# A change to a kernel

A Trainium2 kernel in Tile. Each change is traced through the code before it is run; then its result is given, and at the end why.

## The inputs

From the reference program:

~~~python
D_MODEL = 4096
BATCH = 1
SEQ = 256
DEPTH = 1
D_MIX = D_MODEL
D_POOL = D_MIX // 4
D_ATTN = D_MIX // 2
D_SSM = D_MIX - D_POOL - D_ATTN
POOL_WINDOWS = (2, 4, 8, 16)
N_POOL_GROUPS = len(POOL_WINDOWS)
POOL_GROUP = D_POOL // N_POOL_GROUPS
HEAD_DIM = 128
N_HEADS = D_ATTN // HEAD_DIM
Q_BLOCK = 128
SSM_GROUP = 16
N_SSM_GROUPS = D_SSM // SSM_GROUP
SSM_STATE = 64
D_IN = 2 * D_POOL + 4 * D_ATTN + 2 * D_SSM
EPS = 1e-6
kernel_name = "hybrid_pool_stickbreak_s5_parallel"
_SPLIT_SIZES = (D_POOL, D_POOL, D_ATTN, D_ATTN, D_ATTN, D_ATTN, D_SSM, D_SSM)
_SPLIT_OFFSETS = tuple(int(v) for v in np.cumsum(_SPLIT_SIZES)[:-1])
_drawn_inputs = setup_inputs
def setup_inputs(seed: int = 0) -> dict:
    key = jax.random.key(seed)
    ks = jax.random.split(key, 20)
    f32 = jnp.float32
    nrm = lambda k, shape, s: jax.random.normal(k, shape, f32) * s
    n_idx = jnp.arange(SSM_STATE, dtype=f32)
    return {
        "x": jax.random.normal(ks[0], (BATCH, SEQ, D_MODEL), f32),
        "ln_g": 1.0 + nrm(ks[1], (DEPTH, D_MODEL), 0.02),
        "w_in": nrm(ks[2], (DEPTH, D_MODEL, D_IN), D_MODEL ** -0.5),
        "w_pool": nrm(ks[3], (DEPTH, N_POOL_GROUPS, POOL_GROUP, POOL_GROUP), POOL_GROUP ** -0.5),
        "pool_scale": 1.0 + nrm(ks[4], (DEPTH, D_POOL), 0.1),
        "lam_re": -0.5 + nrm(ks[5], (DEPTH, N_SSM_GROUPS, SSM_STATE), 0.01),
        "lam_im": math.pi * n_idx + nrm(ks[6], (DEPTH, N_SSM_GROUPS, SSM_STATE), 0.01),
        "log_dt": jax.random.uniform(ks[7], (DEPTH, N_SSM_GROUPS), f32,
                                     math.log(1e-3), math.log(1e-1)),
        "b_re": nrm(ks[8], (DEPTH, N_SSM_GROUPS, SSM_STATE, SSM_GROUP), (2 * SSM_GROUP) ** -0.5),
        "b_im": nrm(ks[9], (DEPTH, N_SSM_GROUPS, SSM_STATE, SSM_GROUP), (2 * SSM_GROUP) ** -0.5),
        "c_re": nrm(ks[10], (DEPTH, N_SSM_GROUPS, SSM_GROUP, SSM_STATE), (2 * SSM_STATE) ** -0.5),
        "c_im": nrm(ks[11], (DEPTH, N_SSM_GROUPS, SSM_GROUP, SSM_STATE), (2 * SSM_STATE) ** -0.5),
        "d_skip": nrm(ks[12], (DEPTH, D_SSM), 1.0),
        "w_glu": nrm(ks[13], (DEPTH, D_SSM, 2 * D_SSM), D_SSM ** -0.5),
        "b_glu": nrm(ks[14], (DEPTH, 2 * D_SSM), 0.01),
        "branch_g": 1.0 + nrm(ks[15], (DEPTH, D_MIX), 0.02),
        "w_out": nrm(ks[16], (DEPTH, D_MIX, D_MODEL), (2 * DEPTH * D_MIX) ** -0.5),
        "final_g": 1.0 + nrm(ks[17], (D_MODEL,), 0.02),
    }
def setup_inputs(seed=0):
    import zlib
    import numpy as np
    out = dict(_drawn_inputs(seed))
    spreads = {}
    factors = {'ln_g': 4.689,
     'pool_scale': 2.977,
     'lam_re': 64.0,
     'lam_im': 41.112,
     'log_dt': 41.944,
     'b_re': 57.328,
     'b_im': 57.784,
     'c_re': 58.176,
     'c_im': 58.624,
     'b_glu': 29.004,
     'branch_g': 20.529,
     'final_g': 8.168}
    for name, (base, spread) in spreads.items():
        noise = np.random.default_rng([zlib.crc32(name.encode()), seed]).standard_normal(out[name].shape)
        drawn = base * np.exp(spread * noise) if base else spread * noise
        out[name] = __import__('jax').numpy.asarray(drawn.astype(out[name].dtype))
    for name, factor in factors.items():
        out[name] = (out[name] * factor).astype(out[name].dtype)
    return out
~~~

## The kernel

This version passes the check below. Parts that the changes do not touch are left out, as marked.

~~~python
import math
from collections import deque
import numpy as np
import concourse.bacc as bacc
import concourse.bass as bass
import concourse.tile as tile
from concourse import mybir
from concourse.bass_utils import run_bass_kernel_spmd
F32 = mybir.dt.float32
F32R = mybir.dt.float32r
BF16 = mybir.dt.bfloat16
I32 = mybir.dt.int32
AF = mybir.ActivationFunctionType
ALU = mybir.AluOpType
PSUM = bass.MemoryType.PSUM
P = 128
L = 256
D = 4096
KT = D // P
NU = 512
EPS = 1e-6
QS = 128.0 ** -0.5
WINDOWS = (2, 4, 8, 16)
G0 = 2.0 * math.sqrt(2.0 / math.pi)
MAGIC = 12582912.0
LOAD_AHEAD = 4
SPLIT_AHEAD = 2
HELD = 4
SUMS_AHEAD = 1
SEVEN = (2, 5, 7, 9, 11)
SQUARE_AT = (0, 1, 3, 4, 6, 7, 9, 10)
SSM_FROM = 30
SSM_RATE = 1.5
POOL_X, POOL_G, Q0, K0, V0, A_G, S_U, S_G = 0, 1024, 2048, 4096, 6144, 8192, 10240, 11264
IN_ORDER = (
    [("su", S_U + 512 * i) for i in range(2)]
    + [("px", POOL_X + 512 * i) for i in range(2)]
    + [("pg", POOL_G + 512 * i) for i in range(2)]
    + [("sg", S_G + 512 * i) for i in range(2)]
    + [("v", V0), ("q", Q0), ("k", K0)]
    + [("v", V0 + 512), ("q", Q0 + 512), ("k", K0 + 512)]
    + [("v", V0 + 1024), ("q", Q0 + 1024), ("k", K0 + 1024)]
    + [("glu", n) for n in (1024, 0, 1536, 512)]
    + [("v", V0 + 1536), ("q", Q0 + 1536), ("k", K0 + 1536)]
    + [("ag", A_G + 512 * i) for i in range(4)]
)
OUT_KT = list(range(0, 8)) + list(range(24, 32)) + list(range(8, 24))
N_SUB = 24 * 16 + 4 * 4 + 8 * 16
def body(tc, a, out, ctx):
    nc = tc.nc
    V, S, T = nc.vector, nc.scalar, nc.tensor
    ctx.enter_context(tc.manual_schedule(engines={mybir.EngineType.SP}))
    def side_dma(dst, src):
        d = S.dma_start(dst, src)
        tc.add_manual_dep(
            d.ins, state["gate"],
            mybir.DependencyInfo(mybir.DependencyClass.NoSync, mybir.DependencyReason.DATA),
            reason="after the first loads",
        )
    S.preload_act_table_set("natural_log_exp_and_others")
    def pool(name, bufs=1, **kw):
        return ctx.enter_context(tc.tile_pool(name=name, bufs=bufs, **kw))
    cp = pool("const")
# ... lines 64 to 68 left out
    def tt(o, x, y, op):
        V.tensor_tensor(o, x, y, op)
    def ts(o, x, s1, op0, s2=None, op1=None):
        if s2 is None:
            V.tensor_scalar(o, x, s1, None, op0)
        else:
            V.tensor_scalar(o, x, s1, s2, op0, op1)
    def stt(o, x, s, y, op0, op1):
        V.scalar_tensor_tensor(o, x, s, y, op0, op1)
    def act(o, x, f, **kw):
        S.activation(o, x, f, **kw)
    ident = cp.tile([P, P], F32, name="ident")
    tneg = cp.tile([P, P], F32R, name="tneg")
    oneneg = cp.tile([P, P], F32R, name="oneneg")
    identb = cp.tile([P, P], BF16, name="identb")
    maskb = cp.tile([P, P], BF16, name="maskb")
    ones = cp.tile([P, P], F32, name="ones")
    prm = cp.tile([P, 72], F32, name="prm")
    rtok = cp.tile([P, 2], F32, name="rtok")
    rrow = cp.tile([P, L], F32, name="rrow")
    ln_g = prm[:, 0:32]
    branch_g = prm[:, 32:64]
    d_skip = prm[:, 64:72]
    xhl = xp.tile([P, KT, 2, L], F32R, name="xhl")
    def rsqrt_mean(dst, ss, n, mean_over, tp, tag):
        m = tp.tile([P, n], F32, tag=tag, bufs=3, name="rs_m")
        t = tp.tile([P, n], F32, tag=tag, bufs=3, name="rs_t")
        ts(m, ss, 1.0 / mean_over, ALU.mult, EPS, ALU.add)
        act(t, m, AF.Ln)
        act(dst, t, AF.Exp, scale=-0.5)
        tt(t, dst, m, ALU.mult)
        stt(t, t, -0.5, dst, ALU.mult, ALU.mult)
        stt(dst, t, 1.5, dst, ALU.add, ALU.mult)
    wtiles, htiles = {}, {}
    held = []
    def load_first():
        w = wp.tile([P, 2, NU], F32, tag="w", bufs=LOAD_AHEAD, name="w")
        xt = bp.tile([P, 2, L], F32, tag="k4", bufs=6, name="xt")
        for j in range(2):
            nc.sync.dma_start(w[:, j, :], a["ws"][0, :, j, :])
            if j == 0:
                nc.sync.dma_start(prm, a["prm"])
            nc.sync.dma_start(xt[:, j, :], a["xT"][0, :, j, :])
        wtiles[0], xtiles[0] = w, xt
    def load(i):
        w = wp.tile([P, 2, NU], F32, tag="w", bufs=LOAD_AHEAD, name="w")
        nc.sync.dma_start(w, a["ws"][i])
        wtiles[i] = w
    def hi_lo(dst_hi, dst_lo, src):
        act(dst_hi, src, AF.Copy)
        tt(dst_lo, src, dst_hi.bitcast(F32), ALU.subtract)
    def seven(i):
        return i < N_SUB and subs[i][1] in SEVEN and units[subs[i][0]][0] == "out"
    def sums_seven(i):
        w = wtiles[i]
        left, right = w[:, :, 0:L], w[:, :, L:2 * L]
        t = bp.tile([P, 4, L], F32, tag="k4", bufs=6, name="t7")
        tt(t[:, 0:2, :], right, w[:, 0, :].rearrange("p (c m) -> p c m", c=2), ALU.subtract)
        tt(t[:, 2, :], right[:, 1, :], t[:, 0, :], ALU.subtract)
        tt(t[:, 3, :], left[:, 1, :], t[:, 2, :], ALU.subtract)
        sums = bp.tile([P, 2, 4, L], F32R, tag="k8", bufs=3, name="sums7")
        hi_lo(sums[:, 0], sums[:, 1], t)
        htiles[i] = sums
    def split_seven(i):
        w = wtiles.pop(i)
        raw = []
        for kk in range(2):
            n = L if kk == 0 else NU
            hi = wp.tile([P, NU], F32R, tag="hi", bufs=5, name="hi")
            lo = wp.tile([P, NU], F32R, tag="lo", bufs=5, name="lo")
            hi_lo(hi[:, 0:n], lo[:, 0:n], w[:, kk, 0:n])
            raw.append((hi, lo))
        htiles[i] = (raw, htiles[i])
    def mm_seven(i, s, ps, pp):
        (b11, b2), sums = htiles.pop(i)
        xa, xb, y = xhl[:, 2 * s], xhl[:, 2 * s + 1], state["s7"][s]
        lo_half, hi_half = slice(0, P), slice(P, L)
        first = s == SEVEN[0]
        last = s == SEVEN[-1]
        for o, stat, mov, begin, end in (
            (pp[0], xa[:, :, lo_half], [v[:, 0:L] for v in b11], first, last),
            (ps[:, 0, 0:L], xb[:, :, lo_half], [v[:, 0:L] for v in b2], False, False),
            (ps[:, 0, L:2 * L], y[:, 2], [v[:, L:2 * L] for v in b2], False, False),
            (pp[1], y[:, 0], [sums[:, h, 0] for h in range(2)], False, last),
            (pp[3], xa[:, :, hi_half], [sums[:, h, 1] for h in range(2)], first, last),
            (pp[2], y[:, 1], [sums[:, h, 2] for h in range(2)], False, last),
            (ps[:, 1, 0:L], xb[:, :, hi_half], [sums[:, h, 3] for h in range(2)], False, False),
        ):
            for k, (p, q) in enumerate(((0, 0), (0, 1), (1, 0))):
                T.matmul(o, stat[:, p, :], mov[q], start=begin and k == 0, stop=end and k == 2, skip_group_check=True)
    def join_seven(pp, xr):
        e = bp.tile([P, 4, L], F32, tag="k4", bufs=6, name="e7")
        act(e[:, 0, :], pp[0], AF.Copy)
        tt(e[:, 3, :], e[:, 0, :], pp[2], ALU.add)
        tt(e[:, 1, :], e[:, 3, :], pp[1], ALU.add)
        tt(e[:, 2, :], e[:, 3, :], pp[3], ALU.add)
        tt(e[:, 3, :], e[:, 2, :], pp[1], ALU.add)
        tt(xr, xr, e.rearrange("p (t c) m -> p t (c m)", t=2), ALU.add)
    def sums_of_rows(qp, srcs):
        state["s7"] = {}
        for s in SEVEN:
            xa, xb = srcs(2 * s), srcs(2 * s + 1)
            t = qp.tile([P, 3, P], F32, tag="t", bufs=1, name="ts")
            tt(t[:, 0, :], xa[:, P:L], xb[:, P:L], ALU.add)
            tt(t[:, 1, :], t[:, 0, :], xa[:, 0:P], ALU.subtract)
            tt(t[:, 2, :], xb[:, 0:P], t[:, 1, :], ALU.subtract)
            tt(xa[:, P:L], xa[:, 0:P], xa[:, P:L], ALU.subtract)
            y = qp.tile([P, 3, 2, P], F32R, name="s7_%d" % s)
            hi_lo(y[:, :, 0, :], y[:, :, 1, :], t)
            state["s7"][s] = y
            yield
    def split(i):
        if seven(i):
            return split_seven(i)
        w = wtiles.pop(i)
        for kk in range(2):
            if i < KT // 2:
                split_x(2 * i + kk)
            h = 2 * (i - N_SUB + HELD) + kk
            if h < 0:
                hi = wp.tile([P, NU], F32R, tag="hi", bufs=5, name="hi")
                lo = wp.tile([P, NU], F32R, tag="lo", bufs=5, name="lo")
            elif h < 6:
                if h % 2 == 0:
                    held.append(bp.tile([P, 2, 2, NU], F32R, tag="k8", bufs=3, name="held8"))
                hi, lo = held[-1][:, kk, 0, :], held[-1][:, kk, 1, :]
            else:
                held.append(bp.tile([P, 2, NU], F32R, tag="k4", bufs=6, name="held4"))
                hi, lo = held[-1][:, 0, :], held[-1][:, 1, :]
            made = S.activation(hi, w[:, kk, :], AF.Copy)
            if i == 12:
                state["gate"] = made.ins.name
            tt(lo, w[:, kk, :], hi.bitcast(F32), ALU.subtract)
            htiles[i, kk] = (hi, lo)
    def mm_tok(ps, stat, slot, hi, lo, first, last, toks=(0, 1)):
        for t in toks:
            sl = slice(t * P, t * P + P)
            T.matmul(ps[t], stat[:, slot, 0, sl], hi, start=first, stop=False)
            T.matmul(ps[t], stat[:, slot, 0, sl], lo, start=False, stop=False)
            T.matmul(ps[t], stat[:, slot, 1, sl], hi, start=False, stop=last)
    def mm_chan(ps, slot, hi, lo, first, last):
        for j in range(4):
            o = ps[:, j // 2, (j % 2) * L:(j % 2) * L + L]
            c = slice(j * P, j * P + P)
            T.matmul(o, hi[:, c], xhl[:, slot, 0, :], start=first and j % 2 == 0, stop=False, skip_group_check=True)
            T.matmul(o, hi[:, c], xhl[:, slot, 1, :], start=False, stop=False, skip_group_check=True)
            T.matmul(o, lo[:, c], xhl[:, slot, 0, :], start=False, stop=last, skip_group_check=True)
    state = {}
    xtiles = {}
    x_sums = cp.tile([P, 2, 8], F32, name="x_sums")
    def load_x(piece):
        xt = bp.tile([P, 2, L], F32, tag="k4", bufs=6, name="xt")
        nc.sync.dma_start(xt, a["xT"][piece])
        xtiles[piece] = xt
    def split_x(kt):
        xt = xtiles[kt // 2][:, kt % 2, :]
        act(xhl[:, kt, 0, :], xt, AF.Copy, scale=ln_g[:, kt:kt + 1])
        stt(xhl[:, kt, 1, :], xt, ln_g[:, kt:kt + 1], xhl[:, kt, 0, :].bitcast(F32), ALU.mult, ALU.subtract)
    def square_x(piece):
        xr = bp.tile([P, 2, NU], F32, tag="k4", bufs=6, name="xsq")
        nc.sync.dma_start(xr, a["xr"][piece])
        square_sums(x_sums, xr, piece)
    def norm_x():
        s = cp.tile([P, 2], F32, name="s_x", tag="s_b", bufs=2)
        V.tensor_reduce(s, x_sums, mybir.AxisListType.X, ALU.add)
        rsqrt_mean(rtok, s, 2, D, cp, "rs")
        ps2 = pk.tile([P, 512], F32, tag="ps", bufs=2, name="ps_r")
        for t in range(2):
            rb = cp.tile([P, P], F32, tag="rb", bufs=1, name="rb")
            ts(rb, ones, rtok[:, t:t + 1], ALU.mult)
            T.matmul(ps2[:, t * P:t * P + P], rb, ident, start=t == 0, stop=True, skip_group_check=True)
        V.tensor_copy(rrow, ps2[:, 0:L])
    def log1pexp_parts(z, l):
        act(l, z, AF.Abs)
        act(l, l, AF.Exp, scale=-1.0)
        act(l, l, AF.Ln, bias=1.0)
    def sigmoid_of(z, s):
        log1pexp_parts(z, s)
        stt(s, z, 0.0, s, ALU.min, ALU.subtract)
        act(s, s, AF.Exp)
    def transposed(y, kts, emit):
        for h in range(2):
            ps = pk.tile([P, 512], F32, tag="ps", bufs=2, name="ps_t")
            for c in range(2):
                for t in range(2):
                    T.transpose(ps[:, (c * 2 + t) * P:(c * 2 + t + 1) * P], y[:, t, (h * 2 + c) * P:(h * 2 + c + 1) * P], ident)
            for c in range(2):
                emit(kts[h * 2 + c], ps[:, c * L:c * L + L])
            yield
    def keep(dst):
        def emit(kt, ps):
            act(dst(kt), ps, AF.Copy, scale=branch_g[:, kt:kt + 1])
        return emit
    def direct(kt, ps):
        slot = OUT_KT.index(kt)
        g = branch_g[:, kt:kt + 1]
        act(xhl[:, slot, 0, :], ps, AF.Copy, scale=g)
        stt(xhl[:, slot, 1, :], ps, g, xhl[:, slot, 0, :].bitcast(F32), ALU.mult, ALU.subtract)
    def square_sums(dst, y, n):
        junk = bp.tile([P, 512], BF16, tag="junk", bufs=1, name="junk")
        for t in range(2):
            act(junk, y[:, t, :], AF.Square, accum_out=dst[:, t, n:n + 1])
    def branch_norm(parts, width):
        r = cp.tile([P, 2], F32, name="r_b%d" % width, tag="r_b", bufs=3)
        s = cp.tile([P, 2], F32, name="s_b", tag="s_b", bufs=2)
        V.tensor_reduce(s, parts, mybir.AxisListType.X, ALU.add)
        rsqrt_mean(r, s, 2, width, cp, "rs")
        return r
    def gated(y, r, g1, g2=None):
        for t in range(2):
            stt(y[:, t, :], y[:, t, :], r[:, t:t + 1], g1[:, t, :], ALU.mult, ALU.mult)
        if g2 is not None:
            tt(y, y, g2, ALU.mult)
    pool_sums = cp.tile([P, 2, 2], F32, name="pool_sums")
    ypool = {}
    def pool_unit(u, px):
        yp = bp.tile([P, 2, NU], F32, tag="k4", bufs=6, name="ypool")
        ypool[u] = yp
        for gg in range(2):
            g = 2 * u + gg
            band = ap.tile([P, 3 * P], F32, tag="band", bufs=1, name="band")
            side_dma(band, a["band"][g])
            wpl = ap.tile([P, 2, L], F32, tag="wpl", bufs=1, name="wpl")
            side_dma(wpl, a["wpl"][g])
            psc = ap.tile([P, L], F32, tag="psc", bufs=1, name="psc")
            side_dma(psc, a["psc"][g:g + 1, :].partition_broadcast(P))
            ps = pk.tile([P, 2, L], F32, tag="ps", bufs=2, name="ps_p")
            for c in range(2):
                cc = slice(gg * L + c * P, gg * L + c * P + P)
                T.matmul(ps[:, c, :], px[:, 0, cc], band[:, 0:L], start=c == 0, stop=False, skip_group_check=True)
                T.matmul(ps[:, c, P:L], px[:, 1, cc], band[:, L:L + P], start=False, stop=True, skip_group_check=True)
            yield
            pT = ap.tile([P, 2, L], F32, tag="pT", bufs=1, name="pT")
            act(pT, ps, AF.Copy)
            ps = pk.tile([P, 2, L], F32, tag="ps", bufs=2, name="ps_p2")
# ... lines 304 to 311 left out
    ypT = bp.tile([P, 8, L], F32, tag="k8", bufs=3, name="ypT")
    def pool_gate(u, z):
        sg = bp.tile([P, 2, NU], F32, tag="k4", bufs=6, name="sgm")
        sigmoid_of(z, sg)
        yield
        if u == 0:
            state["r_pool"] = branch_norm(pool_sums, 1024)
        gated(ypool[u], state["r_pool"], z, sg)
        yield
        y = ypool.pop(u)
        yield from transposed(y, [4 * u + c for c in range(4)], keep(lambda kt: ypT[:, kt, :]))
    uT = bp.tile([P, 8, L], F32, tag="k8", bufs=3, name="uT")
    glu = {}
    def ssm_params(sp, k):
        raw = sp.tile([P, 3, 32], F32, name="raw")
        nc.sync.dma_start(raw, a["lam"])
        lre, lim, ldt = raw[:, 0, :], raw[:, 1, :], raw[:, 2, :]
        def tmp(n):
            return sp.tile([P, 32], F32, name=n, tag="sm_" + n)
# ... lines 331 to 335 left out
        e1 = sp.tile([P, 32], I32, name="e1")
        e2 = sp.tile([P, 32], I32, name="e2")
        def exact_exp(o, x):
            ts(r, x, 170.0, ALU.min, -170.0, ALU.max)
            ts(n1, r, 1.4426950408889634, ALU.mult, MAGIC, ALU.add)
            ts(n1, n1, MAGIC, ALU.subtract)
            stt(r, n1, -0.693359375, r, ALU.mult, ALU.add)
            stt(r, n1, 2.12194440054690583e-4, r, ALU.mult, ALU.add)
            ts(q, r, 1.0 / 5040.0, ALU.mult)
            for c in (1.0 / 720, 1.0 / 120, 1.0 / 24, 1.0 / 6, 0.5, 1.0):
                stt(q, q, c, r, ALU.add, ALU.mult)
            ts(q, q, 1.0, ALU.add)
            ts(n2, n1, 0.5, ALU.mult, MAGIC, ALU.add)
            ts(n2, n2, MAGIC, ALU.subtract)
            tt(n1, n1, n2, ALU.subtract)
            ts(e1, n1, 127.0, ALU.add, 8388608.0, ALU.mult)
            ts(e2, n2, 127.0, ALU.add, 8388608.0, ALU.mult)
# ... lines 353 to 363 left out
        ts(n1, th, 1.0 / math.pi, ALU.mult, MAGIC, ALU.add)
        ts(n1, n1, MAGIC, ALU.subtract)
        stt(r, n1, -3.140625, th, ALU.mult, ALU.add)
        stt(r, n1, -9.67502593994140625e-4, r, ALU.mult, ALU.add)
        stt(r, n1, -(math.pi - 3.140625 - 9.67502593994140625e-4), r, ALU.mult, ALU.add)
        ts(n2, n1, 0.5, ALU.mult, MAGIC, ALU.add)
        ts(n2, n2, MAGIC, ALU.subtract)
        stt(n1, n2, -2.0, n1, ALU.mult, ALU.add)
        tt(n1, n1, n1, ALU.mult)
        ts(n1, n1, -2.0, ALU.mult, 1.0, ALU.add)
# ... lines 374 to 376 left out
        for c in (11, 9, 7, 5, 3):
            stt(q, q, (-1.0) ** ((c - 1) // 2) / math.factorial(c), w, ALU.add, ALU.mult)
        stt(q, q, 1.0, r, ALU.add, ALU.mult)
        e_re, e_im = k["pw"][:, 0, 0, :], k["pw"][:, 0, 1, :]
        tt(e_im, q, n1, ALU.mult)
        ts(q, w, -1.0 / math.factorial(14), ALU.mult)
        for c in (12, 10, 8, 6, 4, 2):
            stt(q, q, (-1.0) ** (c // 2) / math.factorial(c), w, ALU.add, ALU.mult)
        ts(q, q, 1.0, ALU.add)
        tt(e_re, q, n1, ALU.mult)
        yield
        f_re, f_im = k["f_re"], k["f_im"]
        tt(q, rho, e_re, ALU.mult)
        ts(q, q, 1.0, ALU.subtract)
        tt(w, rho, e_im, ALU.mult)
        tt(n1, lre, lre, ALU.mult)
# ... lines 393 to 400 left out
        tt(r, q, lim, ALU.mult)
        tt(f_im, f_im, r, ALU.subtract)
        tt(f_im, f_im, n1, ALU.mult)
        yield
        for m in range(1, 8):
# ... lines 406 to 408 left out
            tt(o_re, re, re, ALU.mult)
            tt(o_re, o_re, q, ALU.subtract)
            stt(o_im, re, 2.0, im, ALU.mult, ALU.mult)
        yield
        eb = k["eb"]
# ... lines 414 to 417 left out
    def rotate(e, pw, m, ta, tb):
        n = e.shape[1]
        ta, tb = ta[:, :, :, 0:m], tb[:, :, :, 0:m]
        src = e[:, :, :, 0:m]
        tt(ta, src, pw[:, 0, :].unsqueeze(2).unsqueeze(3).broadcast_to([P, n, 2, m]), ALU.mult)
        tt(tb, src, pw[:, 1, :].unsqueeze(2).unsqueeze(3).broadcast_to([P, n, 2, m]), ALU.mult)
        tt(e[:, :, 0, m:2 * m], ta[:, :, 0, :], tb[:, :, 1, :], ALU.subtract)
        tt(e[:, :, 1, m:2 * m], ta[:, :, 1, :], tb[:, :, 0, :], ALU.add)
        yield
    def ssm(sp, wait_u):
        k = {
            "rho": sp.tile([P, 32], F32, name="rho"),
            "f_re": sp.tile([P, 32], F32, name="f_re"),
            "f_im": sp.tile([P, 32], F32, name="f_im"),
            "pw": sp.tile([P, 8, 2, 32], F32, name="pw"),
            "eb": sp.tile([P, 32, 2, 16], F32, name="eb"),
            "ta": sp.tile([P, 512], F32, name="ta"),
            "tb": sp.tile([P, 512], F32, name="tb"),
# ... lines 436 to 438 left out
        for ct in range(8):
# ... lines 440 to 442 left out
            cr = sp.tile([P, 4, 2, 32], F32, tag="cr", bufs=1, name="cr")
            side_dma(cr, a["cbd"][ct])
            cf = sp.tile([P, 4, 2, 32], F32, tag="cf", bufs=1, name="cf")
# ... lines 446 to 452 left out
            for half in range(2):
                et = sp.tile([P, 2, 2, L], F32, tag="et", name="et")
                g2 = slice(4 * ct + 2 * half, 4 * ct + 2 * half + 2)
                V.tensor_copy(et[:, :, :, 0:16], k["eb"][:, g2, :, :])
                for m in range(4, 8):
                    n = 1 << m
                    for j in range(2):
                        c, sn = (pw[:, m, x, 4 * ct + 2 * half + j:4 * ct + 2 * half + j + 1] for x in range(2))
                        tr = sp.tile([P, 2, P], F32, tag="zl"[j] + "g", bufs=1, name="tr")
# ... lines 462 to 465 left out
                u3 = sp.tile([96, 2, L], F32, tag="u3", bufs=1, name="u3")
# ... lines 467 to 470 left out
                b3 = sp.tile([96, 2, 2, P], F32, tag="b3", bufs=1, name="b3")
                side_dma(b3, a["bst"][2 * ct + half])
                u3r = sp.tile([96, 2, L], F32R, tag="u3r", bufs=1, name="u3r")
                b3r = sp.tile([96, 2, 2, P], F32R, tag="b3r", bufs=1, name="b3r")
# ... lines 475 to 479 left out
                for j in range(2):
                    pr = 4 * ct + 2 * half + j
                    ps = pk.tile([P, 2, L], F32, tag="ps", bufs=2, name="ps_bu")
# ... lines 483 to 490 left out
                    s = sp.tile([P, 2, L], F32, tag="s", bufs=4, name="s")
# ... lines 492 to 502 left out
                    yield
                    tt(s[:, 0, :], ta[:, 0, :], tb[:, 1, :], ALU.subtract)
                    tt(s[:, 1, :], ta[:, 1, :], tb[:, 0, :], ALU.add)
                    ss.append(s)
                    yield
            ps = pk.tile([P, 512], F32, tag="ps", bufs=2, name="ps_y")
# ... lines 509 to 512 left out
            y = sp.tile([P, L], F32, tag="yg", bufs=1, name="y")
            z = sp.tile([P, L], F32, tag="zg", bufs=1, name="z")
            l = sp.tile([P, L], F32, tag="lg", bufs=1, name="l")
            stt(y, uT[:, ct, :], d_skip[:, ct:ct + 1], ps[:, 0:L], ALU.mult, ALU.add)
            act(z, y, AF.Square)
            ts(z, z, 0.044715 * G0, ALU.mult, G0, ALU.add)
# ... lines 519 to 523 left out
    att_sums = cp.tile([P, 2, 4], F32, name="att_sums")
    def attention(lp, g, vt, qt, kt):
        ao = lp.tile([P, 2, NU], F32, name="ao%d" % g)
        aout[g] = ao
        for pair in range(2):
            z = pk.tile([P, 4, L], F32, tag="pz", bufs=1, name="ps_z")
            z0, z1 = z[:, 0:2, :], z[:, 2, :].rearrange("p (c m) -> p c m", c=2)
            for j in range(2):
                h = 2 * pair + j
                T.matmul(z0[:, j, :], kt[:, h, 0:P], qt[:, h, :], start=j == 0, stop=False, skip_group_check=True)
                T.matmul(z1[:, j, :], kt[:, h, P:L], qt[:, h, P:L], start=j == 0, stop=False, skip_group_check=True)
            mb = maskb.unsqueeze(1).broadcast_to([P, 2, P])
            T.matmul(z0[:, :, 0:P], identb, mb, start=False, stop=False, skip_group_check=True)
            T.matmul(z1, identb, mb, start=False, stop=False, skip_group_check=True)
            yield
            zz = z[:, 0:3, :]
            l = apool.tile([P, 3, L], F32, tag="al", bufs=1, name="al")
            log1pexp_parts(zz, l)
            yield
            stt(l, zz, 0.0, l, ALU.max, ALU.add)
            hi = apool.tile([P, 3, L], F32R, tag="ah", bufs=1, name="ah")
            lo = apool.tile([P, 3, L], F32R, tag="ax", bufs=1, name="ax")
            act(hi, l, AF.Copy)
            tt(lo, l, hi.bitcast(F32), ALU.subtract)
            yield
            for part in (hi, lo):
                l1 = part[:, 2, :].rearrange("p (c m) -> p c m", c=2)
                T.matmul(z0, tneg, part[:, 0:2, :], start=False, stop=False, skip_group_check=True)
                T.matmul(z0[:, :, P:L], oneneg, l1, start=False, stop=part is lo, skip_group_check=True)
                T.matmul(z1, tneg, l1, start=False, stop=part is lo, skip_group_check=True)
            yield
            w = apool.tile([P, 3, L], F32, tag="al", bufs=1, name="aw")
            act(w, zz, AF.Exp)
            yield
            po = pk.tile([P, 2, 2, P], F32, tag="ps", bufs=2, name="ps_av")
            for j in range(2):
                hs = slice((2 * pair + j) * P, (2 * pair + j) * P + P)
                w1 = w[:, 2, j * P:j * P + P]
                T.matmul(po[:, 0, j, :], w[:, j, 0:P], vt[:, 0, hs], start=j == 0, stop=True, skip_group_check=True)
                T.matmul(po[:, 1, j, :], w[:, j, P:L], vt[:, 0, hs], start=False, stop=False, skip_group_check=True)
                T.matmul(po[:, 1, j, :], w1, vt[:, 1, hs], start=False, stop=True, skip_group_check=True)
            yield
            V.tensor_copy(ao[:, :, pair * L:pair * L + L], po.rearrange("p t c m -> p t (c m)"))
# ... lines 567 to 569 left out
    def att_gate(lp, u, z):
        sg = bp.tile([P, 2, NU], F32, tag="k4", bufs=6, name="sgm")
        sigmoid_of(z, sg)
        yield
        if u == 0:
            state["r_att"] = branch_norm(att_sums, 2048)
        y = aout[u]
        gated(y, state["r_att"], z, sg)
        yield
        kts = [8 + 4 * u + c for c in range(4)]
        if u < 3:
            if u == 0:
                state["yaT"] = lp.tile([P, 12, L], F32, tag="h16", name="yaT")
            dst = state["yaT"]
            yield from transposed(y, kts, keep(lambda kt: dst[:, kt - 8, :]))
        else:
            yield from transposed(y, kts, direct)
    cur = {}
    def scaled(ps, name):
        z = bp.tile([P, 2, NU], F32, tag="k4", bufs=6, name=name)
        for t in range(2):
            act(z[:, t, :], ps[:, t, :], AF.Copy, scale=rtok[:, t:t + 1])
        return z
    def chan_scaled(dst, ps, scale=None):
        row = rrow.unsqueeze(1).broadcast_to([P, 2, L])
        for h in range(2):
            src = ps[:, h, :].rearrange("p (c m) -> p c m", c=2)
            if scale is None:
                tt(dst[:, 2 * h:2 * h + 2, :], src, row, ALU.mult)
            else:
                stt(dst[:, 2 * h:2 * h + 2, :], src, scale, row, ALU.mult, ALU.mult)
    ssm_q, side_q = deque(), deque()
    def pump(q, n):
        while q and n > 0:
            try:
                if next(q[0], "end") == "end":
                    q.popleft()
                    continue
            except StopIteration:
                q.popleft()
                continue
            n -= 1
    def drain(q):
        pump(q, 1 << 30)
    units = []
    for kind, c in IN_ORDER:
        units.append((kind, c, 8 if kind == "glu" else KT))
    for n in range(8):
        units.append(("out", n, KT))
    subs = []
    for ui, (kind, c, nk) in enumerate(units):
        for s in range(nk // 2):
            subs.append((ui, s))
    assert len(subs) == N_SUB
    nth = {}
# ... lines 625 to 629 left out
    ap = early_ctx.enter_context(tc.tile_pool(name="early", bufs=1))
    sp = ssm_ctx.enter_context(tc.tile_pool(name="ssm", bufs=1, side="right"))
    lp = None
    ep = None
    apool = None
    ssm_q.append(ssm(sp, lambda ct: ct < u_done[0]))
    glu_sums = cp.tile([P, 2, 2], F32, name="glu_sums")
    out_sums = cp.tile([P, 2, 8], F32, name="out_sums")
    sgate = None
    def constants():
        nc.sync.dma_start(ident, a["cst"][0])
        V.memset(ones, 1.0)
        for i, dst in ((1, tneg), (2, oneneg), (3, maskb)):
            raw = cp.tile([P, P], F32, name="raw", tag="rb", bufs=1)
            nc.sync.dma_start(raw, a["cst"][i])
            act(dst, raw, AF.Copy)
        V.tensor_copy(identb, ident)
    def start_att():
        nonlocal apool
        drain(side_q)
        early_ctx.close()
        apool = att_ctx.enter_context(tc.tile_pool(name="att", bufs=1, reuse_waits="tile"))
    def start_late():
        nonlocal lp
        drain(ssm_q)
        ssm_ctx.close()
        lp = late_ctx.enter_context(tc.tile_pool(name="late", bufs=1, side="right", reuse_waits="tile"))
    def start_end():
        nonlocal ep
        drain(side_q)
        late_ctx.close()
        ep = end_ctx.enter_context(tc.tile_pool(name="end", bufs=1, side="right", reuse_waits="tile"))
        state["o"] = ep.tile([P, 2, D], F32, name="o")
    def y_src(i):
        return ypT[:, i, :] if i < 8 else state["ysT"][:, i - 8, :] if i < 16 else state["yaT"][:, i - 16, :]
    def start_out(n):
        if n == 0:
            start_end()
        if n % 2 == 0:
            pz = pk.tile([P, 4, L], F32, tag="pz", bufs=1, name="ps_7")
            pp = [pz[:, j, :] for j in range(4)]
        else:
            pz = [pk.tile([P, 2, L], F32, tag="ps", bufs=2, name="ps_7%d" % j) for j in range(2)]
            pp = [pz[j // 2][:, j % 2, :] for j in range(4)]
        return pp
    def load_out(n):
        xr = bp.tile([P, 2, NU], F32, tag="k4", bufs=6, name="xr")
        nc.sync.dma_start(xr, a["xr"][n])
        fg = ep.tile([P, NU], F32, tag="fg", bufs=2, name="fg")
        nc.sync.dma_start(fg, a["fg"][n:n + 1, :].partition_broadcast(P))
        return xr, fg
    def finish(kind, c, n, ps):
        nonlocal sgate
        if kind == "su":
            if n == 0:
                state["ps0"] = ps
                return
            chan_scaled(uT[:, 4:8, :], ps)
            u_done[0] = 8
        elif kind == "px":
            side_q.append(pool_unit(n, scaled(ps, "px")))
        elif kind == "pg":
            side_q.append(pool_gate(n, scaled(ps, "pgz")))
        elif kind == "sg":
            if n == 0:
                sgate = bp.tile([P, 2, 2 * NU], F32, tag="k8", bufs=3, name="sgate")
            z = scaled(ps, "sgz")
            def sgate_gen(z=z, n=n):
                sg = bp.tile([P, 2, NU], F32, tag="k4", bufs=6, name="sgm")
                sigmoid_of(z, sg)
                yield
                tt(sgate[:, :, n * NU:n * NU + NU], z, sg, ALU.mult)
                yield
            side_q.append(sgate_gen())
        elif kind == "v":
            cur["v"] = scaled(ps, "vt")
        elif kind in ("q", "k"):
            t = bp.tile([P, 4, L], F32, tag="k4", bufs=6, name=kind + "t")
            chan_scaled(t, ps, QS if kind == "q" else None)
            cur[kind] = t
            if kind == "k":
                if apool is None:
                    start_att()
                if n == 2:
                    start_late()
                side_q.append(attention(apool if n < 2 else lp, n, cur["v"], cur["q"], cur["k"]))
        elif kind == "glu":
            bias = lp.tile([P, NU], F32, tag="bias", bufs=1, name="bias")
            side_dma(bias, a["bgl"][n:n + 1, :].partition_broadcast(P))
            y = bp.tile([P, 2, NU], F32, tag="k4", bufs=6, name="gl")
            tt(y, ps, bias.unsqueeze(1).broadcast_to([P, 2, NU]), ALU.add)
            if n % 2 == 0:
                def gate_gen(y=y):
                    sg = bp.tile([P, 2, NU], F32, tag="k4", bufs=6, name="gs")
                    glu["sg"] = sg
                    sigmoid_of(y, sg)
                    yield
                side_q.append(gate_gen())
            else:
                def val_gen(y=y, n=n):
                    tt(y, y, glu.pop("sg"), ALU.mult)
                    yield
                    square_sums(glu_sums, y, n // 2)
                    yield
                    glu[n // 2] = y
                    if n == 3:
                        r = branch_norm(glu_sums, 1024)
                        ysT = bp.tile([P, 8, L], F32, tag="k8", bufs=3, name="ysT")
                        state["ysT"] = ysT
                        for u in range(2):
                            yu = glu.pop(u)
                            gated(yu, r, sgate[:, :, u * NU:u * NU + NU])
                            yield
                            yield from transposed(yu, [24 + 4 * u + c for c in range(4)], keep(lambda kt: ysT[:, kt - 24, :]))
                side_q.append(val_gen())
        elif kind == "ag":
            z = scaled(ps, "agz")
            if n == 2:
                drain(side_q)
                att_ctx.close()
                qp = ctx.enter_context(tc.tile_pool(name="rows", bufs=1, reuse_waits="tile"))
                side_q.append(sums_of_rows(qp, y_src))
            side_q.append(att_gate(lp, n, z))
            if n == 3:
                for i in range(28):
                    hi_lo(xhl[:, i, 0, :], xhl[:, i, 1, :], y_src(i))
        elif kind == "out":
            xr, fg = state["rest"]
            o = state["o"][:, :, n * NU:n * NU + NU]
            tt(o, ps, xr, ALU.add)
            for t in range(2):
                act(xr[:, t, :], o[:, t, :], AF.Square, accum_out=out_sums[:, t, n:n + 1])
            tt(o, o, fg.unsqueeze(1).broadcast_to([P, 2, NU]), ALU.mult)
    def split_glu():
        hhl = lp.tile([P, 8, 2, L], F32R, tag="h16", name="hhl")
        for i in range(8):
            act(hhl[:, i, 0, :], uT[:, i, :], AF.Copy)
            tt(hhl[:, i, 1, :], uT[:, i, :], hhl[:, i, 0, :].bitcast(F32), ALU.subtract)
        return hhl
    loaded = split_to = 0
    hhl = None
    delayed = []
    for i, (ui, s) in enumerate(subs):
# ... lines 773 to 777 left out
        if ui == 1 and s == 12:
            with tc.high_priority():
                norm_x()
                chan_scaled(uT[:, 0:4, :], state.pop("ps0"))
            u_done[0] = 4
        while loaded < min(len(subs), i + 1 + LOAD_AHEAD):
            if loaded == 0:
                load_first()
            else:
                if loaded < KT // 2:
                    load_x(loaded)
                load(loaded)
            loaded += 1
        while split_to < min(len(subs), i + 1 + SPLIT_AHEAD):
            split(split_to)
            split_to += 1
            if seven(split_to + SUMS_AHEAD):
                sums_seven(split_to + SUMS_AHEAD)
        if s == 0:
            ps = pm.tile([P, 2, NU], F32, tag="pm", bufs=2, name="pm")
            psl = [ps[:, t, :] for t in range(2)]
            if kind == "glu" and hhl is None:
                hhl = split_glu()
            if kind == "out":
                state["sums"] = start_out(c)
        if kind == "out" and s == SEVEN[2]:
            state["rest"] = load_out(c)
        if kind == "out" and s in SEVEN:
            mm_seven(i, s, ps, state["sums"])
            if s == SEVEN[-1]:
                join_seven(state["sums"], state["rest"][0])
        else:
            for kk in range(2):
                hi, lo = htiles.pop((i, kk))
                slot = 2 * s + kk
                first, last = slot == 0, slot == nk - 1
                if kind in ("su", "q", "k"):
                    mm_chan(ps, slot, hi, lo, first, last)
                else:
                    late = i >= N_SUB - HELD
                    mm_tok(psl, hhl if kind == "glu" else xhl, slot, hi, lo, first, last, (0,) if late else (0, 1))
                    if late:
                        delayed.append((slot, hi, lo, last))
        if s == nk // 2 - 1:
            n = nth.get(kind, 0)
# ... lines 823 to 825 left out
            if kind == "ag" and n == 3:
                drain(side_q)
        pump(side_q, 3)
        if i >= SSM_FROM:
            want = (i - SSM_FROM) * SSM_RATE
            while ssm_steps[0] < want and ssm_q:
                pump(ssm_q, 1)
                ssm_steps[0] += 1
    o = state["o"]
    n = 7
    ns = slice(n * NU, n * NU + NU)
    xr, fg = state["rest"]
    for t in range(2):
        if t == 1:
            for slot, hi, lo, last in delayed:
                mm_tok(psl, xhl, slot, hi, lo, False, last, (1,))
        tt(o[:, t, ns], psl[t], xr[:, t, :], ALU.add)
        act(xr[:, t, :], o[:, t, ns], AF.Square, accum_out=out_sums[:, t, n:n + 1])
        r = cp.tile([P, 1], F32, name="r_out%d" % t)
        ss = cp.tile([P, 1], F32, name="ss_out%d" % t)
# ... lines 846 to 848 left out
        for h in range(4):
# ... lines 850 to 854 left out
            if h == 3:
                stt(o[:, t, ns], o[:, t, ns], r, fg, ALU.mult, ALU.mult)
                cs = slice(h * 1024, D)
            nc.sync.dma_start(out[rows, cs], o[:, t, cs])
    end_ctx.close()
def layout(x, ln_g, w_in, w_pool, pool_scale, lam_re, lam_im, log_dt, b_re, b_im, c_re, c_im,
# ... lines 861 to 863 left out
    w_in, w_glu, w_out = np.asarray(w_in)[0], np.asarray(w_glu)[0], np.asarray(w_out)[0]
    ws = np.empty((N_SUB, P, 2, NU), f)
    at = 0
    def put(w, cols, order):
        nonlocal at
        n = len(order) // 2
        v = w.reshape(-1, P, w.shape[1])[order, :, cols:cols + NU]
        ws[at:at + n] = v.reshape(n, 2, P, NU).transpose(0, 2, 1, 3)
        at += n
    for kind, c in IN_ORDER:
# ... lines 874 to 896 left out
    def rows(v):
        return np.asarray(v).reshape(32, 2 * 64).T
    lam = np.stack([rows(np.asarray(lam_re)[0]), rows(np.asarray(lam_im)[0]),
                    rows(np.repeat(np.asarray(log_dt)[0][:, None], 64, axis=1))], axis=1).astype(f)
    bst = np.zeros((16, 3, 2, 16, 2, 2, 2, 64), f)
    cbd = np.zeros((8, 2, 64, 4, 2, 2, 16), f)
    for ci, (b, c) in enumerate(((b_re, c_re), (b_im, c_im))):
        b = np.asarray(b)[0].reshape(16, 2, 2, 64, 16)
        c = np.asarray(c)[0].reshape(8, 4, 2, 16, 64)
        for g2 in range(2):
            for blk in range(3):
                bst[:, blk, g2, :, :, ci, g2, :] = b[:, :, g2].transpose(0, 3, 1, 2)
            cbd[:, g2, :, :, ci, g2, :] = c[:, :, g2].transpose(0, 3, 1, 2)
    return {
        "ws": ws,
        "xT": np.ascontiguousarray(x.T.reshape(16, 2, P, L).transpose(0, 2, 1, 3)),
        "xr": np.ascontiguousarray(x.reshape(2, P, 8, NU).transpose(2, 1, 0, 3)),
# ... lines 914 to 924 left out
def build(nc, arrays):
    from contextlib import ExitStack
    a = {k: nc.dram_tensor("in_" + k, v.shape, mybir.dt.from_np(v.dtype), kind="ExternalInput").ap() for k, v in arrays.items()}
    out = nc.dram_tensor("out", (L, D), F32, kind="ExternalOutput").ap()
    with tile.TileContext(nc, schedule_with_timeline_sim=True) as tc:
        with ExitStack() as ctx:
            body(tc, a, out, ctx)
def kernel(**inputs):
    arrays = layout(**inputs)
    nc = bacc.Bacc("TRN2", target_bir_lowering=False, num_devices=1)
    build(nc, arrays)
    r = run_bass_kernel_spmd(nc, [{"in_" + k: v for k, v in arrays.items()}], core_ids=[0])
    return np.asarray(r.results[0]["out"]).reshape(1, L, D)
~~~

## The check

Each version is built for the chip and then run in the instruction-level simulator with its race detector on. The run must end, and the outputs must be finite and agree with the reference within bounds. A version can fail by a data race, a semaphore race, a deadlock, NaN or inf, wrong values, a read of memory that it has not written, or a refusal by the build. The simulator fills memory that was never written with NaN and refuses most reads of bytes that still belong to an earlier tile. Tile gives a tile its slot at its first write; tiles of one tag take their slots in the order in which the code first writes them, while other ready work may be reordered; a deadlock over slots is found when the kernel is built.

## Change 1, to the kernel above

~~~diff
--- before.py
+++ after.py
@@ -26,8 +26,8 @@
 LOAD_AHEAD = 4
 SPLIT_AHEAD = 2
 HELD = 4
-SUMS_AHEAD = 1
-SEVEN = (2, 5, 7, 9, 11)
+SUMS_LOAD_AHEAD = 8
+SEVEN = (1, 4, 7, 10, 13)
 SQUARE_AT = (0, 1, 3, 4, 6, 7, 9, 10)
 SSM_FROM = 30
 SSM_RATE = 1.5
@@ -48,7 +48,7 @@
 N_SUB = 24 * 16 + 4 * 4 + 8 * 16
 def body(tc, a, out, ctx):
     nc = tc.nc
-    V, S, T = nc.vector, nc.scalar, nc.tensor
+    V, S, T, G = nc.vector, nc.scalar, nc.tensor, nc.gpsimd
     ctx.enter_context(tc.manual_schedule(engines={mybir.EngineType.SP}))
     def side_dma(dst, src):
         d = S.dma_start(dst, src)
@@ -99,7 +99,7 @@
         tt(t, dst, m, ALU.mult)
         stt(t, t, -0.5, dst, ALU.mult, ALU.mult)
         stt(dst, t, 1.5, dst, ALU.add, ALU.mult)
-    wtiles, htiles = {}, {}
+    wtiles, htiles, stiles = {}, {}, {}
     held = []
     def load_first():
         w = wp.tile([P, 2, NU], F32, tag="w", bufs=LOAD_AHEAD, name="w")
@@ -119,16 +119,17 @@
         tt(dst_lo, src, dst_hi.bitcast(F32), ALU.subtract)
     def seven(i):
         return i < N_SUB and subs[i][1] in SEVEN and units[subs[i][0]][0] == "out"
-    def sums_seven(i):
-        w = wtiles[i]
-        left, right = w[:, :, 0:L], w[:, :, L:2 * L]
+    def load_sums(i):
         t = bp.tile([P, 4, L], F32, tag="k4", bufs=6, name="t7")
-        tt(t[:, 0:2, :], right, w[:, 0, :].rearrange("p (c m) -> p c m", c=2), ALU.subtract)
-        tt(t[:, 2, :], right[:, 1, :], t[:, 0, :], ALU.subtract)
-        tt(t[:, 3, :], left[:, 1, :], t[:, 2, :], ALU.subtract)
+        nc.sync.dma_start(t.rearrange("p q m -> p (q m)").rearrange("p (k n) -> p k n", k=2), a["ws"][i])
+        G.dma_start(t[:, 0:2, :], a["ws"][i][:, :, L:2 * L], accum_op=ALU.add)
+        G.dma_start(t[:, 3, :], t[:, 0, :], accum_op=ALU.add)
+        G.dma_start(t[:, 2, :], t[:, 3, :], accum_op=ALU.add)
+        stiles[i] = t
+    def split_sums(i):
         sums = bp.tile([P, 2, 4, L], F32R, tag="k8", bufs=3, name="sums7")
-        hi_lo(sums[:, 0], sums[:, 1], t)
-        htiles[i] = sums
+        hi_lo(sums[:, 0], sums[:, 1], stiles.pop(i))
+        return sums
     def split_seven(i):
         w = wtiles.pop(i)
         raw = []
@@ -138,7 +139,7 @@
             lo = wp.tile([P, NU], F32R, tag="lo", bufs=5, name="lo")
             hi_lo(hi[:, 0:n], lo[:, 0:n], w[:, kk, 0:n])
             raw.append((hi, lo))
-        htiles[i] = (raw, htiles[i])
+        htiles[i] = (raw, split_sums(i))
     def mm_seven(i, s, ps, pp):
         (b11, b2), sums = htiles.pop(i)
         xa, xb, y = xhl[:, 2 * s], xhl[:, 2 * s + 1], state["s7"][s]
@@ -151,8 +152,8 @@
             (ps[:, 0, L:2 * L], y[:, 2], [v[:, L:2 * L] for v in b2], False, False),
             (pp[1], y[:, 0], [sums[:, h, 0] for h in range(2)], False, last),
             (pp[3], xa[:, :, hi_half], [sums[:, h, 1] for h in range(2)], first, last),
-            (pp[2], y[:, 1], [sums[:, h, 2] for h in range(2)], False, last),
-            (ps[:, 1, 0:L], xb[:, :, hi_half], [sums[:, h, 3] for h in range(2)], False, False),
+            (pp[2], y[:, 1], [sums[:, h, 3] for h in range(2)], False, last),
+            (ps[:, 1, 0:L], xb[:, :, hi_half], [sums[:, h, 2] for h in range(2)], False, False),
         ):
             for k, (p, q) in enumerate(((0, 0), (0, 1), (1, 0))):
                 T.matmul(o, stat[:, p, :], mov[q], start=begin and k == 0, stop=end and k == 2, skip_group_check=True)
@@ -160,18 +161,17 @@
         e = bp.tile([P, 4, L], F32, tag="k4", bufs=6, name="e7")
         act(e[:, 0, :], pp[0], AF.Copy)
         tt(e[:, 3, :], e[:, 0, :], pp[2], ALU.add)
-        tt(e[:, 1, :], e[:, 3, :], pp[1], ALU.add)
+        stt(e[:, 1, :], e[:, 3, :], -1.0, pp[1], ALU.mult, ALU.subtract)
         tt(e[:, 2, :], e[:, 3, :], pp[3], ALU.add)
-        tt(e[:, 3, :], e[:, 2, :], pp[1], ALU.add)
+        stt(e[:, 3, :], e[:, 2, :], -1.0, pp[1], ALU.mult, ALU.subtract)
         tt(xr, xr, e.rearrange("p (t c) m -> p t (c m)", t=2), ALU.add)
-    def sums_of_rows(qp, srcs):
-        state["s7"] = {}
-        for s in SEVEN:
+    def sums_of_rows(qp, srcs, which):
+        for s in which:
             xa, xb = srcs(2 * s), srcs(2 * s + 1)
             t = qp.tile([P, 3, P], F32, tag="t", bufs=1, name="ts")
-            tt(t[:, 0, :], xa[:, P:L], xb[:, P:L], ALU.add)
-            tt(t[:, 1, :], t[:, 0, :], xa[:, 0:P], ALU.subtract)
-            tt(t[:, 2, :], xb[:, 0:P], t[:, 1, :], ALU.subtract)
+            tt(t[:, 0, :], xb[:, P:L], xa[:, P:L], ALU.subtract)
+            stt(t[:, 1, :], t[:, 0, :], -1.0, xa[:, 0:P], ALU.mult, ALU.subtract)
+            tt(t[:, 2, :], xb[:, 0:P], t[:, 1, :], ALU.add)
             tt(xa[:, P:L], xa[:, 0:P], xa[:, P:L], ALU.subtract)
             y = qp.tile([P, 3, 2, P], F32R, name="s7_%d" % s)
             hi_lo(y[:, :, 0, :], y[:, :, 1, :], t)
@@ -748,8 +748,11 @@
                 drain(side_q)
                 att_ctx.close()
                 qp = ctx.enter_context(tc.tile_pool(name="rows", bufs=1, reuse_waits="tile"))
-                side_q.append(sums_of_rows(qp, y_src))
+                state["s7"] = {}
+                side_q.append(sums_of_rows(qp, y_src, [s for s in SEVEN if s < 12]))
             side_q.append(att_gate(lp, n, z))
+            if n == 2:
+                side_q.append(sums_of_rows(qp, y_src, [s for s in SEVEN if s >= 12]))
             if n == 3:
                 for i in range(28):
                     hi_lo(xhl[:, i, 0, :], xhl[:, i, 1, :], y_src(i))
@@ -788,11 +791,11 @@
                     load_x(loaded)
                 load(loaded)
             loaded += 1
+        if seven(i + SUMS_LOAD_AHEAD):
+            load_sums(i + SUMS_LOAD_AHEAD)
         while split_to < min(len(subs), i + 1 + SPLIT_AHEAD):
             split(split_to)
             split_to += 1
-            if seven(split_to + SUMS_AHEAD):
-                sums_seven(split_to + SUMS_AHEAD)
         if s == 0:
             ps = pm.tile([P, 2, NU], F32, tag="pm", bufs=2, name="pm")
             psl = [ps[:, t, :] for t in range(2)]
~~~

### Trace

1. Hunks in order.
 - Constants: `SUMS_AHEAD` is replaced by `SUMS_LOAD_AHEAD = 8`; `SEVEN` becomes (1, 4, 7, 10, 13).
 - `G = nc.gpsimd` is bound, and a `stiles` dict is added.
 - `sums_seven` becomes `load_sums` (one SP load and three accumulating GpSimd DMAs into a `k4` tile) and `split_sums` (a `k8` tile).
 - `split_seven` calls `split_sums`.
 - `mm_seven`: sums index 3 now goes to `pp[2]`, and index 2 to `ps[:, 1, 0:L]`.
 - `join_seven`: two adds become negated `stt`.
 - `sums_of_rows`: signs change, and it takes `which`.
 - `finish`, "ag": `state["s7"]` is created there, and the rows are split around `att_gate(2)`.
 - Main loop: `load_sums(i + 8)` runs before the splits; the old sums call is removed.

2. Sums in `t`. The load views `t` as [P, 2, 512], matching `a["ws"][i]`, so q0=B11, q1=B12, q2=B21, q3=B22. `t[:, 0:2, :]` adds `[:, :, L:2*L]`, shape [P, 2, 256] on both sides: q0=B11+B12, q1=B12+B22. Then q3 += q0 gives B11+B12+B22, and q2 += q3 gives the sum of all four. Every sign is plus, where the old code subtracted. Is the product still right?

3. Let A' have its second K block negated, and B' have B12 and B21 negated. Then A'B' is C with its second column block negated. The old formulas on A', B' need S1=A21-A22, S2=A21-A22-A11, S3=A11-A21, S4=-A12-S2, T1=-(B11+B12), T2=B11+B12+B22, T3=B12+B22, T4=-(sum of four).
 The code has y0=A22-A21=-S1, y1=-y0-A11=S2, y2=A12+y1=-S4, and `xa` high half=S3.

4. Products:
 - `pp[0]`=A11·B11.
 - `pp[1]`=y0·q0=(-S1)(-T1)=P5.
 - `pp[3]`=S3·q1=P7.
 - `pp[2]`=y1·q3=S2·T2=P6.
 - `ps[:,0,0:L]`=A12·B21.
 - `ps[:,0,L:]`=y2·B22=-P3, right for a negated second column.
 - `ps[:,1,0:L]`=A22·q2, equal to A22'·T4, unchanged in sign.

 Join: e3=P1+P6=U2, e1=-U2-P5, e2=U2+P7, e3=-e2-P5. The second-column blocks e1 and e3 are negated back and the first column is untouched. The swap of indices 2 and 3 matches step 2, so the algebra is right.

5. Legality of the accumulating DMAs. The Trainium skill's DMA page gives accumulation during DMA to GpSimd only; these are on `G`, float32 to float32, without a cast. It also warns that an accumulate reads its destination and writes it later, and that an earlier DMA on the same queue does not order a later one. Here each step touches bytes of tile `t` named by the previous one: add 1 overwrites what the SP load wrote, add 2 reads q0 from add 1, add 3 reads q3 from add 2. All are tracked accesses of one tile, on which Tile places completion waits. `hi_lo` in `split_sums` reads `t` after all of them. The DRAM side is read only.

6. PSUM starts. `first` is now s=1; order pp0 (start), pp1, then pp3 (start), pp2. pp0/pp1 share one 2 KiB bank and pp2/pp3 another, so each start precedes its bank mate's first write. `ps` starts at slot 0 through `mm_tok`, because s=0 is not in `SEVEN`; slot 31 (s=15) stops it.

7. s=13 of unit 7 lies inside `HELD` (s=12..15), as 11 did not. `split` returns early into `split_seven`, so h=2,3 are skipped. s=12 appends held8 at h=0, s=14 at h=4, s=15 two held4 at h=6,7; `held[-1]` is always the one just appended. `mm_seven` writes both token halves at once; `delayed` holds slots 24, 25, 28..31 for token 1 with start False, and slot 31 carries `last`. Addition order is free. `k8` order is sums7(10), held8(12), sums7(13), held8(14): the fourth needs only sums7(10), read at s=10.

8. `k4` with six slots: does an eight-ahead load lock up? t7(s') is written at s'-8 and read by the split at s'-2. Steady order: t7(10)@2, t7(13)@5, xr@7, t7(1)@9, t7(4)@12, e@13, t7(7)@15, t7(10)@2, t7(13)@5. The seventh can take the slot of t7(10), split at s=8; the next that of t7(13), split at 11; the next that of e, read at s=13. Each release depends on code earlier than the requester, whose weight loads already stand earlier on SP (`load` runs to i+4 before `load_sums`). Last unit: xr, two held4 and e live, with no new t7 since `i < N_SUB`.

9. The ag-to-out transition. t7(1), t7(4), t7(7) are written at ag3 s=9, 12, 15; then agz(3), sgm(3), then t7(10). agz(2) and sgm(2) finish within the first few pumps of ag3. sums7(1) in `k8` is written at ag3 s=15 while ypT and ysT are live: third slot, free once sgate is read. sums7(4), at out s=2, follows the `hi_lo` that reads ypT and ysT. No cycle.

10. Rows. s=1, 4, 7, 10 read `y_src` 2..21: ypT, ysT and yaT 4,5; everything queued earlier, `att_gate(1)` included, is drained at n==2. s=13 reads y_src(26), (27) = yaT 10, 11, written by `att_gate(2)` (kt 16..19, index 8..11); its generator is queued after that gate. Could the `hi_lo` loop of n==3 come before it in code? About ten steps are queued and three are pumped per iteration over 16 iterations, so they end well before. Slots 26 and 27 are below 28, so the changed high half reaches `xhl`.

11. `hi`/`lo` with bufs 5: the sixth tile of a run waits for the b11 of sub i, read by the first three matmuls of `mm_seven(i)`. Their inputs were made at least two iterations earlier, so nothing circular. In `join_seven`, each `stt` has one PSUM input, `pp[1]`, within the skill's limit for VectorE. `load_out` at s=7 precedes the join at s=13. Row tiles keep their number and size.

12. Weighing. No fault was found in algebra, slot order, row order or the held tail. The left-out lines of `finish` and `layout` are not touched by the diff. The riskiest new access is `G.dma_start(t[:, 3, :], t[:, 0, :], accum_op=ALU.add)`, reading q0 just after another accumulate wrote it; the tracked overlap on `t` closes it. Remaining doubt is on builder or simulator treatment of accumulating DMAs. The forecast is a pass.

Verdict before the run: it passes the check (chance of passing: 80 in 100).

### Result

The version passed the check. It also gave the right result on a Trainium2 chip.

## Why change 1 passed

A near version read memory that it had not written, or went out of bounds:

~~~text
RuntimeError: Attempt to read data for sbuf tensor yaT_12208 (id: 2243) accessed memory that's potentially conflicting with
  - hhl_9819 (line 765, 
~~~

From that version to this one:

~~~diff
--- before.py
+++ after.py
@@ -166,7 +166,6 @@
         stt(e[:, 3, :], e[:, 2, :], -1.0, pp[1], ALU.mult, ALU.subtract)
         tt(xr, xr, e.rearrange("p (t c) m -> p t (c m)", t=2), ALU.add)
-    def sums_of_rows(qp, srcs):
-        state["s7"] = {}
-        for s in SEVEN:
+    def sums_of_rows(qp, srcs, which):
+        for s in which:
             xa, xb = srcs(2 * s), srcs(2 * s + 1)
             t = qp.tile([P, 3, P], F32, tag="t", bufs=1, name="ts")
@@ -750,6 +749,9 @@
                 att_ctx.close()
                 qp = ctx.enter_context(tc.tile_pool(name="rows", bufs=1, reuse_waits="tile"))
-                side_q.append(sums_of_rows(qp, y_src))
+                state["s7"] = {}
+                side_q.append(sums_of_rows(qp, y_src, [s for s in SEVEN if s < 12]))
             side_q.append(att_gate(lp, n, z))
+            if n == 2:
+                side_q.append(sums_of_rows(qp, y_src, [s for s in SEVEN if s >= 12]))
             if n == 3:
                 for i in range(28):
~~~

The riskiest place is the new last entry of `SEVEN`, 13. For it `sums_of_rows` reads `y_src(26)` and `y_src(27)`, which are `state["yaT"][:, 10, :]` and `[:, 11, :]`. Those rows are written by `att_gate(2)`, whose kts 16 to 19 land in yaT 8 to 11.

Before the change the largest entry was 11. It reads y_src 22 and 23, yaT 6 and 7, which `att_gate(1)` wrote and `drain(side_q)` at `n == 2` completed.

`side_q` runs its generators in order. The line that keeps this version right is the second `side_q.append(sums_of_rows(qp, y_src, [s for s in SEVEN if s >= 12]))`, placed after `side_q.append(att_gate(lp, n, z))`.

The near version queued all five entries ahead of that gate. Its message names a read of yaT that conflicts with hhl. Both tiles use tag "h16" in `lp` with one buffer; hhl is 16 KiB per partition and yaT 12 KiB, so the unwritten yaT 10 and 11 lie over hhl's bytes. The message names no reading instruction; the pair is likely the row sums of s=13. The rule, that bytes still belonging to an earlier tile may not be read, comes from the check and the message.

The trace in hindsight. Step 10 decided it: it mapped s=13 to yaT 10 and 11, found `att_gate(2)` as writer, and closed on "its generator is queued after that gate". Recounted, the queue holds four row steps, four gate steps and one more, nine, against three pumped per iteration, so the `hi_lo` loop comes later. The algebra of steps 2 to 4 and the slot orders of steps 7 and 8 recount correctly. No step that the verdict rests on is false. The final ranking put the accumulating DMA first; the near version shows the row order was the place that broke. The pass and the chip result settle the open doubt on the three accumulating DMAs for this kernel. Step 12 speaks of left-out lines of `finish`, but `finish` is printed whole; of the two functions it names, only `layout` has lines left out.

To carry over. When a change moves the indices that a queued generator reads, map each new index to the generator that writes it, and check that the writer stands earlier in the queue, above all where the tile shares a tag with an earlier one.
